# A change to a kernel

A Trainium2 kernel in raw Bass. Each change is traced through the code before it is run; then its result is given, and at the end why.

## The inputs

From the reference program:

~~~python
D_MODEL = 1024
BATCH = 1
SEQ = 1024
DEPTH = 1
HEAD_DIM = 64
ATTN_WIDTH = 3 * D_MODEL // 4
N_ATTN_HEADS = ATTN_WIDTH // HEAD_DIM
CONV_WIDTH = D_MODEL - ATTN_WIDTH
MIX_WIDTH = ATTN_WIDTH + CONV_WIDTH
IN_WIDTH = 4 * ATTN_WIDTH + 4 * CONV_WIDTH
CONV_K = 3
DILATED_PATTERNS = ((128, 1), (512, 4), (2048, 16))
BLOCK = 128
ROPE_THETA = 10000.0
NORM_EPS = 1e-6
N_MEM = 256
EPS = 1e-6
MLSTM_HEADS = 4
MLSTM_HEAD_DIM = D_MODEL // MLSTM_HEADS
MLSTM_DIM = MLSTM_HEADS * MLSTM_HEAD_DIM
MLSTM_CHUNK = 128
CONV_WIDTH_2 = 4
SGU_GROUPS = 8
SGU_GROUP_DIM = D_MODEL // SGU_GROUPS
SGU_DIM = SGU_GROUPS * SGU_GROUP_DIM
SGU_CHUNK = 128
N_BRANCH = 2
IN_WIDTHS = (2 * MLSTM_DIM, MLSTM_DIM, MLSTM_DIM, MLSTM_HEADS, MLSTM_HEADS, SGU_DIM, SGU_DIM, N_BRANCH * D_MODEL)
IN_DIM = sum(IN_WIDTHS)
SPLIT_POINTS = tuple(int(s) for s in np.cumsum(IN_WIDTHS)[:-1])
XATTN_HEADS = 4
XATTN_HEAD_DIM = D_MODEL // XATTN_HEADS
XATTN_DIM = XATTN_HEADS * XATTN_HEAD_DIM
def setup_inputs(seed=0):
    out = dict(first_inputs(seed))
    for name, value in second_inputs(seed + 1).items():
        if name != "x":
            out[name + "_2"] = value
    return out
def setup_inputs(seed=0):
    import zlib
    import numpy as np
    out = dict(_drawn_inputs(seed))
    spreads = {}
    factors = {'norm_post_g': 4.059,
     'norm_mix_g_2': 3.753,
     'b_gate_2': 8.0,
     'conv_b_2': 49.031,
     'mh_norm_g_2': 6.629,
     'sgu_norm_g_2': 8.0,
     'b_s_2': 5.117,
     'norm_x_g_2': 8.0,
     'norm_mem_g_2': 8.0,
     'norm_moe_g_2': 3.042,
     'b_rg_2': 34.19,
     'b_re_2': 19.67,
     'norm_f_g_2': 7.917}
    for name, (base, spread) in spreads.items():
        noise = np.random.default_rng([zlib.crc32(name.encode()), seed]).standard_normal(out[name].shape)
        drawn = base * np.exp(spread * noise) if base else spread * noise
        out[name] = __import__('jax').numpy.asarray(drawn.astype(out[name].dtype))
    for name, factor in factors.items():
        out[name] = (out[name] * factor).astype(out[name].dtype)
    return out
~~~

## The kernel

This version passes the check below. Parts that the changes do not touch are left out, as marked.

~~~python
from contextlib import ExitStack
import numpy as np
import concourse.bass as bass
from concourse import mybir
F32 = mybir.dt.float32
F32R = mybir.dt.float32r
I32 = mybir.dt.int32
U32 = mybir.dt.uint32
ALU = mybir.AluOpType
ACT = mybir.ActivationFunctionType
AX = mybir.AxisListType.X
P = 128
D = 1024
S = 1024
KC = D // P
# ... lines 16 to 51 left out
    inv = np.float32(10000.0) ** (-np.arange(32, dtype=np.float32) * np.float32(2.0) / np.float32(64))
    ang = np.arange(S, dtype=np.float32)[:, None] * inv[None, :].astype(np.float32)
    c["cos"][:] = np.cos(ang).reshape(NT, P, 32).transpose(1, 0, 2).reshape(P, -1)
    c["sin"][:] = np.sin(ang).reshape(NT, P, 32).transpose(1, 0, 2).reshape(P, -1)
    d = p[:, None] + (S - P) - np.arange(S)[None, :]
    n = sum(((d >= 0) & (d <= w) & (d % r == 0)).astype(np.float32) for w, r in ((128, 1), (512, 4), (2048, 16)))
    c["logc"][:] = np.where(n > 0, np.log(np.maximum(n, 1)) / np.float32(SCALE), NEG)
    return np.ascontiguousarray(np.concatenate([c[n] for n in CONST_COLS], axis=1).astype(np.float32))
class Tally:
    def __init__(self, nc, ctx, name):
        self.sem, self.n = ctx.enter_context(nc.semaphore(name)), 0
    def inc(self, ins, by=1):
        ins.then_inc(self.sem, by)
        self.n += by
        return self.n
class Core:
    def __init__(self, nc, io, ctx):
        self.nc, self.io, self.ctx, self.in_use = nc, io, ctx, []
        self.small = ctx.enter_context(nc.sbuf_tensor("const_small", [P, CONST_AT["cos"]], F32))
        self.const_in, self.const_rest = (ctx.enter_context(nc.semaphore(n)) for n in ("const_in", "const_rest"))
        self.dve_chain = Tally(nc, ctx, "dve_chain")
        self.act_chain = Tally(nc, ctx, "act_chain")
        self.pool_chain = Tally(nc, ctx, "pool_chain")
    def sem(self, name):
        self.in_use.append(self.nc.alloc_semaphore(name=name))
        return self.in_use[-1]
    def retire_semaphores(self, keep=()):
        kept = {id(x) for x in keep}
        self.nc.clear_and_free_semaphores([x for x in self.in_use if id(x) not in kept])
        self.in_use = [x for x in self.in_use if id(x) in kept]
        self.nc.all_engine_barrier()
    def const(self, name):
        return self.small[:, CONST_AT[name]:CONST_AT[name] + CONST_COLS[name]]
    def const_dram(self, name):
        return self.io["consts"][:, CONST_AT[name]:CONST_AT[name] + CONST_COLS[name]]
    def vstep(self, dve, ins):
        dve.wait_ge(self.dve_chain.sem, self.dve_chain.inc(ins))
    def astep(self, act, ins):
        act.wait_ge(self.act_chain.sem, self.act_chain.inc(ins))
    def gstep(self, pool, ins):
        pool.wait_ge(self.pool_chain.sem, self.pool_chain.inc(ins))
class Split:
    def __init__(self, nc, stack, name, shape, side=None):
        self.hi = stack.enter_context(nc.sbuf_tensor(f"{name}_hi", shape, F32R, side=side))
        self.lo = stack.enter_context(nc.sbuf_tensor(f"{name}_lo", shape, F32R, side=side))
class Weights:
    def __init__(self, c, stack, tag, sources, groups, R=12, pre=KC, first=None, side=None):
        nc, tag = c.nc, f"{tag}_w"
        self.c, self.tag, self.sources, self.groups, self.R, self.pre = c, tag, sources, groups, R, pre
        self.n_first = first or R
        self.raw = c.raw
        self.hi1 = stack.enter_context(nc.sbuf_tensor(f"{tag}_hi", [P, self.n_first, BANK], F32R, side=side))
        self.lo1 = stack.enter_context(nc.sbuf_tensor(f"{tag}_lo", [P, self.n_first, BANK], F32R, side=side))
        self.raw_in = [c.sem(f"{tag}_raw_in{b}") for b in range(2)]
        self.hi_done, self.lo_done = c.sem(f"{tag}_hi_done"), c.sem(f"{tag}_lo_done")
        self.chunk_used = c.sem(f"{tag}_chunk_used")
        self.done, self.freed = c.sem(f"{tag}_done"), c.sem(f"{tag}_freed")
        self.sems = self.raw_in + [self.hi_done, self.lo_done, self.chunk_used, self.done, self.freed]
        self.landed, total = [], [0, 0]
        for q in range(2 * len(sources)):
            total[q % 2] += 16 * len(sources[q // 2][0])
            self.landed.append(total[q % 2])
        self.first = {i: min((g for g, x in enumerate(groups) if x[0] == i), default=0) for i in range(len(sources))}
        self.last = {i: max((g for g, x in enumerate(groups) if x[0] == i), default=0) for i in range(len(sources))}
        self.n_chunks = KC * len(sources)
    def extend(self, stack):
        nc, n = self.c.nc, self.R - self.n_first
        self.hi2 = stack.enter_context(nc.sbuf_tensor(f"{self.tag}_hi_rest", [P, n, BANK], F32R))
        self.lo2 = stack.enter_context(nc.sbuf_tensor(f"{self.tag}_lo_rest", [P, n, BANK], F32R))
    def hi(self, n):
        slot = n % self.R
        return self.hi1[:, slot, :] if slot < self.n_first else self.hi2[:, slot - self.n_first, :]
    def lo(self, n):
        slot = n % self.R
        return self.lo1[:, slot, :] if slot < self.n_first else self.lo2[:, slot - self.n_first, :]
    def part(self, i0, i1):
# ... lines 128 to 134 stand in the diff
        for q in range(q0, 2 * len(self.sources) if q1 is None else q1):
            pieces, w = self.sources[q // 2]
            if q >= 2:
                sp.wait_ge(self.lo_done, 4 * (q - 1))
            at, k0 = 0, KC // 2 * (q % 2)
            for src in pieces:
                wide = src.shape[-1]
                sp.dma_start(self.half(q, w)[:, :, at:at + wide], src[:, k0:k0 + KC // 2, :]
                             ).then_inc(self.raw_in[q % 2], 16)
                at += wide
    def round_hi(self, engine, emit, n):
        w = self.sources[n // KC][1]
        q = n // (KC // 2)
        engine.wait_ge(self.raw_in[q % 2], self.landed[q])
        if n >= self.R:
            i, k = divmod(n - self.R, KC)
            if k == KC - 1:
                engine.wait_ge(self.done, self.last[i] + 1)
            else:
                engine.wait_ge(self.chunk_used, (KC - 1) * i + k + 1)
        emit(self.hi(n)[:, 0:w], self.half(q, w)[:, n % (KC // 2), :]).then_inc(self.hi_done, 1)
    def take_lo(self, engine, emit, n):
        w = self.sources[n // KC][1]
        engine.wait_ge(self.hi_done, n + 1)
        emit(self.lo(n)[:, 0:w], self.half(n // (KC // 2), w)[:, n % (KC // 2), :],
             self.hi(n)[:, 0:w].bitcast(F32), ALU.subtract).then_inc(self.lo_done, 1)
    def prepare(self, pool, n0=0, n1=None):
# ... lines 162 to 169 stand in the diff
            return
        i = self.groups[g][0]
        spare = min(KC, self.R - KC)
        copy = lambda out, in_: self.c.nc.scalar.activation(out, in_, ACT.Copy)
        if g == 0:
            for n in range(self.pre, KC):
                self.round_hi(act, copy, n)
        if i + 1 < len(self.sources):
            for first, lo, hi in ((self.first[i] == g, 0, spare), (self.last[i] == g, spare, KC)):
                if first:
                    for n in range(KC * (i + 1) + lo, KC * (i + 1) + hi):
                        if n >= self.pre:
                            self.round_hi(act, copy, n)
def by_rows(w, a, b):
    return w.rearrange("(p k) n -> p k n", k=KC)[:, :, a:b]
def by_chunks(w, a, b):
    return w.rearrange("(k p) n -> p k n", p=P)[:, :, a:b]
def products(pe, out, stationary, moving, start, stop):
    (a, b), (x, y) = stationary, moving
    pe.matmul(out, a, x, start=start, stop=False)
    pe.matmul(out, a, y, start=False, stop=False)
    return pe.matmul(out, b, x, start=False, stop=stop)
class Banks:
    N = 4
    def __init__(self, c, stack, tag):
        self.c, self.tag = c, tag
        self.two = [stack.enter_context(c.nc.psum_tensor(f"{tag}_ps", [P, 2, BANK], F32)), None]
    def extend(self, stack):
        self.two[1] = stack.enter_context(self.c.nc.psum_tensor(f"{self.tag}_ps_rest", [P, 2, BANK], F32))
    def __call__(self, g):
        return self.two[g % 4 // 2][:, g % 2, :]
def run_ahead(pe, weights, hT, banks, steps):
    for g, k in steps:
        i, kind, a, w, t = weights.groups[g]
        if g == weights.first[i]:
            pe.wait_ge(weights.lo_done, KC * i + k + 1)
        w_hi, w_lo = weights.hi(KC * i + k), weights.lo(KC * i + k)
        if kind == "rows":
            tok, col = slice(t * P, (t + 1) * P), slice(a, a + w)
            products(pe, banks(g)[:, 0:w], (hT.hi[:, k, tok], hT.lo[:, k, tok]), (w_hi[:, col], w_lo[:, col]), k == 0, False)
        else:
            tok, col = slice(t * w, (t + 1) * w), slice(a, a + P)
            products(pe, banks(g)[:, 0:w], (w_hi[:, col], w_lo[:, col]), (hT.hi[:, k, tok], hT.lo[:, k, tok]), k == 0, False)
def matmul_groups(pe, weights, hT, ps, n_banks, span=None, begun=0):
    for g in span or range(len(weights.groups)):
        i, kind, a, w, t = weights.groups[g]
        if g >= n_banks:
            pe.wait_ge(weights.freed, g - n_banks + 1)
        x = hT(i) if callable(hT) else hT
        bank = ps(g) if callable(ps) else ps[:, g % n_banks, :]
        for k in range(weights.pre if g < begun else 0, KC):
            n = KC * i + k
            if g == weights.first[i]:
                pe.wait_ge(weights.lo_done, n + 1)
            w_hi, w_lo = weights.hi(n), weights.lo(n)
            if kind == "rows":
                tok, col = slice(t * P, (t + 1) * P), slice(a, a + w)
                acts = (x.hi[:, k, tok], x.lo[:, k, tok])
                ins = products(pe, bank[:, 0:w], acts, (w_hi[:, col], w_lo[:, col]),
                               k == 0, k == KC - 1)
            else:
                tok, col = slice(t * w, (t + 1) * w), slice(a, a + P)
                acts = (x.hi[:, k, tok], x.lo[:, k, tok])
                ins = products(pe, bank[:, 0:w], (w_hi[:, col], w_lo[:, col]), acts,
                               k == 0, k == KC - 1)
            if g == weights.last[i] and k < KC - 1:
                ins.then_inc(weights.chunk_used, 1)
        ins.then_inc(weights.done, 1)
        yield g
def first_weights(c, stack):
    w = c.io["w_in"]
    qk_cols, v_at, g_at, c_at = 2 * AW, 2 * AW, 3 * AW, 4 * AW
    sources, groups, at = [], [], {}
    for i in range(qk_cols // BANK):
        sources.append(([by_rows(w, i * BANK, (i + 1) * BANK)], BANK))
        groups += [(i, "rows", 0, BANK, t) for t in range(NT)]
    at["v"] = len(groups)
# ... lines 247 to 263 left out
    weights = Weights(c, stack, "p1", sources, groups, R=11, pre=0)
    weights.at = at
# ... lines 266 to 291 left out
def project_first(c, weights, hT, q_dram, k_dram, v_dram, mixT, heads):
# ... lines 293 to 299 left out
    with ExitStack() as s:
# ... lines 301 to 329 left out
        with nc.Block() as block:
# ... lines 331 to 355 left out
            def _(pool):
# ... lines 357 to 363 left out
                pool.wait_ge(weights.lo_done, KC)
                weights.take_los(pool, (KC, weights.n_chunks))
# ... lines 366 to 393 left out
            def _(dve):
                def take_lo(g):
                    dve.wait_ge(rot_hi, g + 1)
                    if g >= 2:
                        dve.wait_ge(lo_out[g % 2], 32 * (g // 2))
                    nc.vector.tensor_tensor(qk_lo[:, g % 2, :, :], pt[:, g % 2, :].rearrange("p (j n) -> p j n", j=4),
                                            qk_hi[:, g % 2, :, :].bitcast(F32), ALU.subtract).then_inc(rot_lo, 1)
# ... lines 401 to 437 left out
                for n in range(KC):
                    weights.take_lo(dve, nc.vector.tensor_tensor, n)
                take_low_rows(1)
                for t in range(2, NT):
# ... lines 442 to 448 left out
                    if t >= 3:
                        take_lo(t - 3)
                take_low_rows(NT - 1)
                for g in range(NT - 2, n_qk):
                    rotate(g)
                    take_lo(g - 1)
                take_lo(n_qk - 1)
# ... lines 456 to 559 left out
def attention(c, heads, q_dram, k_dram, v_dram, mixT, next_weights):
# ... lines 561 to 598 left out
    with ExitStack() as s:
# ... lines 600 to 635 left out
        with nc.Block() as block:
# ... lines 637 to 738 left out
            def _(dve):
# ... lines 740 to 752 left out
                def take_lo(n):
                    g, j = group_of(n)
                    at = first_column(g, j)
                    dve.wait_ge(hi_kept, n + 1)
                    m = turn_at["block", n]
                    nc.vector.tensor_tensor(pT_lo[:, n % 4, at:], ps_t[:, m % 2, at:], pT_hi[:, n % 4, at:].bitcast(F32),
                                            ALU.subtract).then_inc(lo_kept, 1)
# ... lines 760 to 767 left out
                for kind, n in items():
                    if kind == "row":
                        maxes(n)
                    if late is not None:
                        take_lo(late)
# ... lines 773 to 816 left out
def out_weights(c, stack, tag, w):
    sources = [([by_chunks(w, n * BANK, (n + 1) * BANK)], BANK) for n in range(2)]
    return Weights(c, stack, tag, sources, [], R=2 * KC, pre=2 * KC, side="right")
def project_out(c, tag, weights, plain, cols, src, dst, gain, hT_lo=None, post_gain=None, next_weights=None, keep=None,
# ... lines 821 to 823 left out
    with ExitStack() as s:
# ... lines 825 to 851 left out
        with nc.Block() as block:
            @block.sync
            def _(sp):
# ... lines 855 to 860 left out
                for t in range(NT):
# ... lines 862 to 871 left out
                    if t == 1:
                        if next_weights:
                            sp.wait_ge(weights.lo_done, 2 * KC)
# ... lines 875 to 890 left out
            def _(pool):
                for t in range(NT):
# ... lines 893 to 896 left out
                    if next_weights and t >= 1:
                        n = next_weights.pre
                        next_weights.prepare(pool, n * (t - 1) // (NT - 1), n * t // (NT - 1))
            @block.tensor
            def _(pe):
# ... lines 902 to 916 left out
                pe.wait_ge(weights.lo_done, 2 * KC)
# ... lines 918 to 975 left out
            def _(dve):
                def take_lo(t):
                    dve.wait_ge(h_hi, t + 1)
                    nc.vector.tensor_tensor(tile(hT_lo, t), pt[:, :].rearrange("p (k n) -> p k n", k=KC),
                                            tile(cols, t).bitcast(F32), ALU.subtract).then_inc(h_lo, 1)
# ... lines 981 to 996 left out
                for t in range(NT):
# ... lines 998 to 1006 left out
                    if t >= 1 and not router:
                        take_lo(t - 1)
                    scale(t)
                if not router:
                    take_lo(NT - 1)
# ... lines 1012 to 1017 left out
def mixer_weights(c, stack):
# ... lines 1019 to 1036 left out
    return Weights(c, stack, "p2", sources, groups, pre=6, first=6)
SGU_PANELS, GATE_PANELS, QKV_PANELS = (0, 6), (6, 10), (10, 16)
def spatial_gate(c, weights, hT, ps, yb_dram, y_out):
    nc, io = c.nc, c.io
    groups = weights.groups
    span, halves, chunks = weights.part(*SGU_PANELS)
    per = len(span) // 3
    NB = 4
    yb_t = yb_dram.rearrange("(t p) d -> t p d", p=P)
    with ExitStack() as s:
        sv = s.enter_context(nc.sbuf_tensor("sgu_v", [P, NT, D], F32))
        gb = s.enter_context(nc.sbuf_tensor("sgu_gate", [P, NB, BANK], F32))
        gbias = s.enter_context(nc.sbuf_tensor("sgu_gate_bias", [P, D], F32))
        gain = s.enter_context(nc.sbuf_tensor("sgu_gain", [P, D], F32))
        sq = s.enter_context(nc.sbuf_tensor("sgu_sq", [P, D], F32))
        ws = s.enter_context(nc.sbuf_tensor("sgu_ws", [P, 8, P], F32))
        bs = s.enter_context(nc.sbuf_tensor("sgu_bs", [P, 8], F32))
        ss = s.enter_context(nc.sbuf_tensor("sgu_ss", [P, 2 * NT], F32))
        eps = s.enter_context(nc.sbuf_tensor("sgu_eps", [P, 1], F32))
        pm = s.enter_context(nc.psum_tensor("sgu_pm", [P, 4, BANK], F32))
        done, freed = weights.done, weights.freed
        small_in = c.sem("sgu_small_in")
        eps_ready, ws_ready, v_ready = c.sem("sgu_eps_ready"), c.sem("sgu_ws_ready"), c.sem("sgu_v_ready")
        rms_ready, gated = c.sem("sgu_rms"), c.sem("sgu_gated")
        gate_ready, mixed, mix_kept = c.sem("sgu_gate_ready"), c.sem("sgu_mixed"), c.sem("sgu_mix_kept")
        with nc.Block() as block:
            @block.sync
            def _(sp):
                weights.load(sp, *halves)
                for t in range(NT):
                    sp.wait_ge(gated, per + NT + t + 1)
                    sp.dma_start(yb_t[t], sv[:, t, :]).then_inc(y_out, 16)
            @block.gpsimd
            def _(pool):
                pool.dma_start(gain[:, :], io["sgu_norm_g_2"].partition_broadcast(P)).then_inc(small_in, 16)
                pool.dma_start(gbias[:, :], io["b_gate_2"][D:2 * D].partition_broadcast(P)).then_inc(small_in, 16)
                pool.dma_start(ws[:, :, :], io["w_s_T"].rearrange("g s t -> s g t")).then_inc(small_in, 16)
                with nc.allow_non_contiguous_dma(reason="1024 biases, once"):
                    pool.dma_start(bs[:, :].unsqueeze(2), io["b_s_2"].rearrange("g (t o) -> t g o", o=1)
                                   ).then_inc(small_in, 16)
                weights.take_los(pool, chunks)
            @block.tensor
            def _(pe):
                for g in matmul_groups(pe, weights, hT, ps, NB, range(span.start, span.stop + 1), 2):
                    if g == per + NB - 1:
                        pe.wait_ge(ws_ready, 1)
                        pe.wait_ge(v_ready, NT)
                        for n in range(16):
                            sg, half = divmod(n, 2)
                            if n >= 4:
                                pe.wait_ge(mix_kept, n - 3)
                            pe.matmul(pm[:, n % 4, :].rearrange("p (c d) -> p c d", c=4), ws[:, sg, :],
                                      sv[:, 4 * half:4 * half + 4, sg * P:(sg + 1) * P], start=True, stop=True
                                      ).then_inc(mixed, 1)
            @block.scalar
            def _(act):
                act.wait_ge(eps_ready, 1)
                weights.before(act, 0)
                for g in span:
                    i, kind, a, wd, t = groups[g]
                    n = i % 2
                    if g + 1 < span.stop:
                        weights.before(act, g + 1)
                    if g >= per + NB and g < 2 * per:
                        act.wait_ge(gated, g - NB - per + 1)
                    if g < 2 * per:
                        act.wait_ge(done, g + 1)
                        dst = sv[:, t, n * BANK:(n + 1) * BANK] if g < per else gb[:, g % NB, :]
                        nc.scalar.activation(dst, ps(g), ACT.Gelu_apprx_tanh).then_inc(freed, 1)
                    else:
                        act.wait_ge(freed, g + 1)
                        nc.scalar.activation(gb[:, g % NB, :], gb[:, g % NB, :], ACT.Sigmoid).then_inc(gate_ready, 1)
                    if g < per and n == 1:
                        act.wait_ge(freed, g + 1)
                        c.astep(act, nc.scalar.activation(sq[:, :], sv[:, t, :], ACT.Square,
                                                          accum_out=ss[:, t:t + 1]))
                    if g == per - 1:
                        nc.scalar.activation(ss[:, NT:], ss[:, 0:NT], ACT.Sqrt, scale=1.0 / D,
# ... lines 1115 to 1120 stand in the diff
                                        ALU.mult).then_inc(ws_ready, 1)
                dve.wait_ge(rms_ready, 1)
                c.vstep(dve, nc.vector.reciprocal(ss[:, 0:NT], ss[:, NT:]))
                for t in range(NT):
                    nc.vector.scalar_tensor_tensor(sv[:, t, :], sv[:, t, :], ss[:, t:t + 1], gain[:, :],
                                                   ALU.mult, ALU.mult).then_inc(v_ready, 1)
                for n in range(16):
                    sg, half = divmod(n, 2)
                    dve.wait_ge(mixed, n + 1)
                    nc.vector.tensor_scalar(sv[:, 4 * half:4 * half + 4, sg * P:(sg + 1) * P],
                                            pm[:, n % 4, :].rearrange("p (c d) -> p c d", c=4), bs[:, sg:sg + 1],
                                            None, ALU.add).then_inc(mix_kept, 1)
                dve.wait_ge(mix_kept, 16)
                for g in range(per, 3 * per + 1):
                    if 2 * per <= g < 3 * per:
                        n = groups[g][0] % 2
                        dve.wait_ge(done, g + 1)
                        dve.wait_ge(gated, g - per - NB + 1)
                        dve.wait_ge(freed, g)
                        nc.vector.tensor_tensor(gb[:, g % NB, :], ps(g), gbias[:, n * BANK:(n + 1) * BANK],
                                                ALU.add).then_inc(freed, 1)
                    if g > per:
                        i, kind, a, wd, t = groups[g - 1]
                        n = i % 2
                        if g - 1 < 2 * per:
                            dve.wait_ge(freed, g)
                        else:
                            dve.wait_ge(gate_ready, g - 2 * per)
                        y = sv[:, t, n * BANK:(n + 1) * BANK]
                        if g > 2 * per:
                            dve.wait_ge(gated, g - 2 * per)
                        nc.vector.tensor_tensor(y, y, gb[:, (g - 1) % NB, :], ALU.mult).then_inc(gated, 1)
def output_gate(c, weights, hT, ps, og_dram, y_out, out):
    nc, io = c.nc, c.io
    groups = weights.groups
    span, halves, chunks = weights.part(*GATE_PANELS)
    NB = 4
    og_t = og_dram.rearrange("(t p) d -> t p d", p=P)
    with ExitStack() as s:
        og = s.enter_context(nc.sbuf_tensor("og", [P, NT, D], F32))
        ga = s.enter_context(nc.sbuf_tensor("og_gate", [P, NB, BANK], F32))
        gbias = s.enter_context(nc.sbuf_tensor("og_bias", [P, D], F32))
        gain = s.enter_context(nc.sbuf_tensor("og_gain", [P, D], F32))
        done, freed = weights.done, weights.freed
        bias_in, gate_ready, gated = c.sem("og_bias_in"), c.sem("og_gate_ready"), c.sem("og_gated")
        with nc.Block() as block:
            @block.sync
            def _(sp):
                sp.dma_start(gbias[:, :], io["b_gate_2"][0:D].partition_broadcast(P)).then_inc(bias_in, 16)
                sp.dma_start(gain[:, :], io["mh_norm_g_2"].partition_broadcast(P)).then_inc(bias_in, 16)
                weights.load(sp, *halves)
                for t in range(NT):
                    sp.wait_ge(gated, NT + t + 1)
                    sp.dma_start(og_t[t], og[:, t, :]).then_inc(out, 16)
            @block.gpsimd
            def _(pool):
                weights.take_los(pool, chunks)
            @block.tensor
            def _(pe):
                for g in matmul_groups(pe, weights, hT, ps, NB, range(span.start + 1, span.stop + 1)):
                    pass
            @block.scalar
            def _(act):
                gates = 0
                weights.before(act, span.start)
                act.wait_ge(y_out, 16 * NT)
                for g in span:
                    i, kind, a, wd, t = groups[g]
                    if g + 1 < span.stop:
                        weights.before(act, g + 1)
                    if (i - GATE_PANELS[0]) % 2 == 0:
                        act.wait_ge(done, g + 1)
                        act.wait_ge(freed, g)
                        n = (i - GATE_PANELS[0]) // 2
                        nc.scalar.activation(og[:, t, n * BANK:(n + 1) * BANK], ps(g),
                                             ACT.Sigmoid).then_inc(freed, 1)
                    else:
# ... lines 1198 to 1221 left out
def project_qkv(c, weights, hT, ps, qk_dram, v_dram, maxima, carry, cols, decay, og_out):
# ... lines 1223 to 1227 left out
    g0 = span.start
    n_q, n_v = g0 + NT, g0 + NT + 2 * NSUB
    v_rows = v_dram.rearrange("(t p) d -> t p d", p=P)
    with ExitStack() as s:
# ... lines 1232 to 1253 left out
        with nc.Block() as block:
# ... lines 1255 to 1258 left out
            def _(pool):
# ... lines 1260 to 1278 left out
                weights.take_los(pool, chunks_)
            @block.tensor
            def _(pe):
                for g in matmul_groups(pe, weights, hT, ps, NB, range(g0 + 1, span.stop)):
                    if g == g0 + 2:
# ... lines 1284 to 1301 left out
            def _(act):
# ... lines 1303 to 1308 left out
                def row_step(g):
                    if g == g0 + 4:
                        act.wait_ge(absd, 1)
                        nc.scalar.activation(rows[:, R_T, :], rows[:, R_T, :], ACT.Exp, scale=-1.0).then_inc(expd, 1)
                    if g == g0 + 5:
# ... lines 1314 to 1321 left out
                weights.before(act, g0)
# ... lines 1323 to 1410 left out
def mlstm(c, qk_dram, v_dram, maxima, carry, cols, decay, og_dram, yb_dram, mT, next_weights):
# ... lines 1412 to 1414 left out
    with ExitStack() as s:
# ... lines 1416 to 1447 left out
        with nc.Block() as block:
# ... lines 1449 to 1468 left out
            def _(pool):
# ... lines 1470 to 1473 left out
                for t in range(NT):
# ... lines 1475 to 1485 left out
                    upto = next_weights.pre * (t + 1) // NT
# ... lines 1487 to 1644 left out
                def keys(t):
                    act.wait_ge(k_turned, t + 1)
                    if t >= 1:
                        act.wait_ge(c_done, MH * t)
                    for h in range(MH):
                        ins = nc.scalar.activation(kn[:, h * MD:(h + 1) * MD], p_t[:, h * MD:(h + 1) * MD],
                                                   ACT.Copy, scale=cols[:, t, C_WS, h:h + 1])
                    ins.then_inc(kn_ready, 1)
                def scale_rows(t):
                    act.wait_ge(rstd_ready, t + 1)
                    for h in range(MH):
                        rows = hh[:, t % 2, h * MD:(h + 1) * MD]
                        ins = nc.scalar.activation(rows, rows, ACT.Copy, scale=ss[:, 2, h:h + 1])
                    ins.then_inc(rows_scaled, 1)
                def keep_mixed(t):
                    act.wait_ge(m_turned, t + 1)
                    nc.scalar.activation(mT[:, :, t * P:(t + 1) * P], p_t[:, :].rearrange("p (k n) -> p k n", k=KC),
                                         ACT.Copy).then_inc(m_kept, 1)
                load_chunk(act, 0, KC, 2 * KC)
                act.wait_ge(start, 1)
                exps(0)
                keys(0)
                for t in range(NT):
                    if t + 1 < NT:
                        exps(t + 1)
                    if t >= 1:
                        keys(t)
                        scale_rows(t - 1)
                    for h in range(MH):
                        act.wait_ge(h_ready, MH * t + h + 1)
                        if h == 0 and t >= 1:
                            act.wait_ge(rms_ready, t)
                        c.astep(act, nc.scalar.activation(sq[:, :], hh[:, t % 2, h * MD:(h + 1) * MD], ACT.Square,
                                                          accum_out=ss[:, 0, h:h + 1]))
                    if t >= 1:
                        act.wait_ge(rstd_ready, t)
                    nc.scalar.activation(ss[:, 1, :], ss[:, 0, :], ACT.Sqrt, scale=1.0 / MD, bias=eps[:, :]
                                         ).then_inc(rms_ready, 1)
                    if t >= 1:
                        keep_mixed(t - 1)
                keep_mixed(NT - 1)
def memory_weights(c, stack):
    wq, wkv = c.io["w_xq_2"], c.io["w_xkv_2"]
    sources, groups = [], []
    for n in range(D // BANK):
        groups += [(len(sources), "cols", (pair + sub) * P, BANK, half)
                   for pair in range(0, BANK // P, 2) for half in range(2) for sub in range(2)]
        sources.append(([by_rows(wq, n * BANK, (n + 1) * BANK)], BANK))
    for n in range(D // BANK):
        groups += [(len(sources), "cols", sub * P, NMEM, 0) for sub in range(BANK // P)]
        sources.append(([by_rows(wkv, n * BANK, (n + 1) * BANK)], BANK))
    for n in range(D // BANK):
        groups += [(len(sources), "rows", 0, BANK, t) for t in range(NMEM // P)]
        sources.append(([by_rows(wkv, D + n * BANK, D + (n + 1) * BANK)], BANK))
    return Weights(c, stack, "p3", sources, groups, pre=4, first=4)
def memory_projections(c, weights, hT, ps, q_dram, qT, kT, v):
    nc, io = c.nc, c.io
    groups = weights.groups
    n_q = sum(1 for g in groups if g[0] < 2)
    mem_t = io["mem_2"].rearrange("(t p) d -> t p d", p=P)
    NB, TM = 4, NMEM // P
    with ExitStack() as s:
        mnT = Split(nc, s, "mnT", [P, KC, NMEM])
        qs = s.enter_context(nc.sbuf_tensor("xp_q", [P, NB, BANK], F32))
        x = s.enter_context(nc.sbuf_tensor("nm_x", [P, TM, D], F32))
        xs = s.enter_context(nc.sbuf_tensor("nm_xs", [P, TM, D], F32))
        junk = s.enter_context(nc.sbuf_tensor("nm_junk", [P, D], F32))
        gain = s.enter_context(nc.sbuf_tensor("nm_g", [P, D], F32))
        ss = s.enter_context(nc.sbuf_tensor("nm_ss", [P, 3, TM], F32))
        eps = s.enter_context(nc.sbuf_tensor("nm_eps", [P, 1], F32))
        pt = s.enter_context(nc.psum_tensor("nm_ps", [P, TM, D], F32))
        done, freed = weights.done, weights.freed
        q_out, q_in = [c.sem(f"xp_q_out{b}") for b in range(NB)], c.sem("xp_q_in")
        x_in, eps_ready, rms_ready, scaled = c.sem("nm_x_in"), c.sem("nm_eps"), c.sem("nm_rms"), c.sem("nm_scaled")
        turned, rounded, rest = c.sem("nm_turned"), c.sem("nm_rounded"), c.sem("nm_rest")
        def memory_tile(t):
            return slice(t * P, (t + 1) * P)
# ... lines 1722 to 1728 stand in the diff
                    sp.dma_start(x[:, t, :], mem_t[t]).then_inc(x_in, 16)
                sp.dma_start(gain[:, :], io["norm_mem_g_2"].partition_broadcast(P)).then_inc(x_in, 16)
                weights.load(sp, 2)
                sp.wait_ge(done, n_q)
                for b in range(NB):
                    sp.wait_ge(q_out[b], 16 * n_q // NB)
                for j in range(KC):
                    sp.dma_start(qT[:, j, :], q_dram[j]).then_inc(q_in, 16)
                sp.wait_ge(q_in, 16 * KC)
            @block.tensor
            def _(pe):
                for g in matmul_groups(pe, weights, lambda i: mnT if i >= 2 else hT, ps, NB, begun=2):
                    if g in (3, 5):
                        t = (g - 3) // 2
                        pe.wait_ge(scaled, t + 1)
                        for k in range(KC):
                            ins = pe.transpose(pt[:, t, k * P:(k + 1) * P], xs[:, t, k::KC], c.const("ident"))
                        ins.then_inc(turned, 1)
                    if g == n_q - 1:
                        pe.wait_ge(rest, TM)
            @block.scalar
            def _(act):
                weights.before(act, 0)
                act.wait_ge(eps_ready, 1)
                act.wait_ge(x_in, 16 * (TM + 1))
                for g, (i, kind, a, wd, t) in enumerate(groups):
                    if g in (0, 2):
                        u = g // 2
                        c.astep(act, nc.scalar.activation(junk[:, :], x[:, u, :], ACT.Square, accum_out=ss[:, 0, u:u + 1]))
                        nc.scalar.activation(ss[:, 1, u:u + 1], ss[:, 0, u:u + 1], ACT.Sqrt, scale=1.0 / D,
                                             bias=eps[:, :]).then_inc(rms_ready, 1)
                    if g in (5, 7):
                        u = (g - 5) // 2
                        act.wait_ge(turned, u + 1)
                        nc.scalar.activation(mnT.hi[:, :, memory_tile(u)], pt[:, u, :].rearrange("p (k n) -> p k n", k=KC),
                                             ACT.Copy).then_inc(rounded, 1)
                    weights.before(act, g + 1)
                    act.wait_ge(done, g + 1)
                    panel = i % 2
                    if i < 2:
                        if g >= NB:
                            act.wait_ge(q_out[g % NB], 16 * (g // NB))
                        out = qs[:, g % NB, :]
                    elif i < 4:
                        out = kT[:, 4 * panel + a // P, :]
                    else:
                        out = v[:, t, panel * BANK:(panel + 1) * BANK]
                    nc.scalar.activation(out, ps(g)[:, 0:wd], ACT.Copy).then_inc(freed, 1)
                    if i < 2:
                        act.wait_ge(freed, g + 1)
                        act.dma_start(q_dram[4 * panel + a // P, :, t * BANK:(t + 1) * BANK], out).then_inc(q_out[g % NB], 16)
# ... lines 1780 to 1785 stand in the diff
                    c.vstep(dve, nc.vector.reciprocal(ss[:, 2, t:t + 1], ss[:, 1, t:t + 1]))
                    nc.vector.scalar_tensor_tensor(xs[:, t, :], x[:, t, :], ss[:, 2, t:t + 1], gain[:, :],
                                                   ALU.mult, ALU.mult).then_inc(scaled, 1)
                for t in range(TM):
                    dve.wait_ge(rounded, t + 1)
                    nc.vector.tensor_tensor(mnT.lo[:, :, memory_tile(t)], pt[:, t, :].rearrange("p (k n) -> p k n", k=KC),
                                            mnT.hi[:, :, memory_tile(t)].bitcast(F32), ALU.subtract).then_inc(rest, 1)
def memory_attention(c, qT, kT, v, oT, next_weights):
    nc = c.nc
    steps = [(h, half, t) for h in range(4) for half in range(2) for t in range(4)]
    N, R = len(steps), MD ** -0.5
    with ExitStack() as s:
        pr = s.enter_context(nc.sbuf_tensor("xa_p", [P, 3, NMEM], F32))
        pT = s.enter_context(nc.sbuf_tensor("xa_pT", [P, 2, 2, BANK], F32))
        mx = s.enter_context(nc.sbuf_tensor("xa_max", [P, 4, N], F32))
        ps = s.enter_context(nc.psum_tensor("xa_ps", [P, 3, BANK], F32))
        pt = s.enter_context(nc.psum_tensor("xa_pt", [P, 2, BANK], F32))
        po = s.enter_context(nc.psum_tensor("xa_po", [P, 2, BANK], F32))
        scored, maxed, expd, normed = (c.sem(f"xa_{n}") for n in ("scored", "maxed", "expd", "normed"))
        turned, kept, summed, out_kept = (c.sem(f"xa_{n}") for n in ("turned", "kept", "summed", "out_kept"))
        with nc.Block() as block:
            @block.sync
            def _(sp):
                next_weights.load(sp)
            @block.gpsimd
            def _(pool):
                next_weights.prepare(pool)
            @block.tensor
            def _(pe):
                def scores(i):
                    h, half, t = steps[i]
                    if i >= 3:
                        pe.wait_ge(expd, i - 2)
                    at = (4 * half + t) * P
                    for k in range(2):
                        ins = pe.matmul(ps[:, i % 3, 0:NMEM], qT[:, 2 * h + k, at:at + P], kT[:, 2 * h + k, :],
                                        start=(k == 0), stop=(k == 1))
                    ins.then_inc(scored, 1)
                def turn(i):
                    pe.wait_ge(normed, i + 1)
                    if i >= 2:
                        pe.wait_ge(kept, i - 1)
                    for m in range(2):
                        ins = pe.transpose(pt[:, i % 2, m * P:(m + 1) * P], pr[:, i % 3, m * P:(m + 1) * P], c.const("ident"))
                    ins.then_inc(turned, 1)
                def values(q):
                    pe.wait_ge(kept, 4 * (q + 1))
                    h = q // 2
                    for e in range(2):
                        n = 2 * q + e
                        if n >= 2:
                            pe.wait_ge(out_kept, n - 1)
                        for m in range(2):
                            ins = pe.matmul(po[:, n % 2, :], v[:, m, (2 * h + e) * P:(2 * h + e + 1) * P],
                                            pT[:, q % 2, m, :], start=(m == 0), stop=(m == 1))
                        ins.then_inc(summed, 1)
                for i in range(N + 4):
                    if i < N:
                        scores(i)
                    if 2 <= i <= N + 1:
                        turn(i - 2)
                    if i >= 7 and i % 4 == 3:
                        values((i - 7) // 4)
            @block.vector
            def _(dve):
                for i in range(N + 1):
                    if i < N:
                        dve.wait_ge(scored, i + 1)
                        c.vstep(dve, nc.vector.tensor_reduce(mx[:, 0, i:i + 1], ps[:, i % 3, 0:NMEM], AX, ALU.max))
                        nc.vector.tensor_scalar(mx[:, 1, i:i + 1], mx[:, 0, i:i + 1], -R, None, ALU.mult
                                                ).then_inc(maxed, 1)
                    if i >= 1:
                        n = i - 1
                        dve.wait_ge(expd, n + 1)
                        c.vstep(dve, nc.vector.reciprocal(mx[:, 3, n:n + 1], mx[:, 2, n:n + 1]))
                        nc.vector.tensor_scalar(pr[:, n % 3, :], pr[:, n % 3, :], mx[:, 3, n:n + 1], None, ALU.mult
# ... lines 1862 to 1896 left out
def route(c, expert_weights, pl, bias, gates, slot_token, slot_row, extra_expert, n_rest, xg):
    nc = c.nc
    NR = NG + NE
    with ExitStack() as s:
# ... lines 1901 to 1924 left out
        pre, expd, chosen, cleared = c.sem("rt_pre"), c.sem("rt_expd"), c.sem("rt_chosen"), c.sem("rt_cleared")
# ... lines 1926 to 1948 left out
        def route_act(act):
            act.wait_ge(pre, 1)
            nc.scalar.activation(e4[:, :, :], e4[:, :, :], ACT.Exp).then_inc(expd, 1)
            act.wait_ge(pre, 2)
            nc.scalar.activation(v2[:, :], v2[:, :], ACT.Exp).then_inc(expd, 1)
        def route_dve(dve):
# ... lines 1955 to 1968 left out
            V.tensor_tensor(e4[:, :, :], lg[:, :, 0:NG], bc(gm[:, :], NG), ALU.subtract).then_inc(pre, 1)
# ... lines 1970 to 1978 left out
            V.tensor_tensor(v2[:, :], v2[:, :], v1[:, :], ALU.subtract).then_inc(pre, 1)
# ... lines 1980 to 2080 left out
def experts(c, weights, xn, y_rows, slot_token, slot_row, n_rest, xg, x3, tail, gates, out, routing):
# ... lines 2082 to 2108 left out
    with ExitStack() as s:
# ... lines 2110 to 2146 left out
        with nc.Block() as block:
# ... lines 2148 to 2339 left out
            def _(dve):
                route_dve(dve)
                def take_lo(n):
                    m, b, half = pieces[n]
                    dve.wait_ge(hi_done, n + 1)
                    nc.vector.tensor_tensor(w_lo[:, n % RING, :], raw_half(n), w_hi[:, n % RING, :].bitcast(F32),
                                            ALU.subtract).then_inc(down_lo if m == "w2" else up_lo, 1)
# ... lines 2347 to 2358 left out
                take_lo(0)
                take_lo(1)
                keep_x(0)
                take_lo(2)
                for n, m, b, half in steps():
                    if n is not None and n + 3 in pieces:
                        take_lo(n + 3)
# ... lines 2366 to 2441 left out
def build(nc, io):
# ... lines 2443 to 2452 left out
    with ExitStack() as ctx:
# ... lines 2454 to 2459 left out
        with ExitStack() as late:
            with ExitStack() as front:
# ... lines 2462 to 2465 left out
                with ExitStack() as left:
                    with ExitStack() as s:
# ... lines 2468 to 2478 left out
                        steps = [(g, k) for g in range(2) for k in range(mixer.pre)]
# ... lines 2480 to 2494 left out
                with ExitStack() as left:
                    with rows, ExitStack() as s:
# ... lines 2497 to 2502 left out
                        steps = [(g, k) for g in range(2) for k in range(memory.pre)]
# ... lines 2504 to 2541 left out
~~~

## The check

Each version is built for the chip and then run in the instruction-level simulator with its race detector on. The run must end, and the outputs must be finite and agree with the reference within bounds. A version can fail by a data race, a semaphore race, a deadlock, NaN or inf, wrong values, a read of memory that it has not written, or a refusal by the build. The simulator fills memory that was never written with NaN and refuses most reads of bytes that still belong to an earlier tile.

## Change 1, to the kernel above

~~~diff
--- before.py
+++ after.py
@@ -128,7 +128,7 @@
         end = min(i1 + 1, len(self.sources))
         g0 = self.first[i0]
         g1 = self.last[i1 - 1] + 1
-        return range(g0, g1), (2 * (i0 + 1), 2 * end), (self.pre if i0 == 0 else KC * (i0 + 1), KC * end)
+        return range(g0, g1), (2 * (i0 + 1), 2 * end), (KC if i0 == 0 else KC * (i0 + 1), KC * end)
     def half(self, q, w):
         return self.raw[:, q % 2, 0:KC // 2 * w].rearrange("p (k n) -> p k n", n=w)
     def load(self, sp, q0=0, q1=None):
@@ -162,8 +162,13 @@
         for n in range(n0, self.pre if n1 is None else n1):
             self.round_hi(pool, self.c.nc.gpsimd.tensor_copy, n)
             self.take_lo(pool, self.c.nc.gpsimd.tensor_tensor, n)
-    def take_los(self, pool, chunks=None):
-        for n in range(*(chunks or (self.pre, self.n_chunks))):
+    def take_first_los(self, dve):
+        for n in range(self.pre, KC):
+            self.take_lo(dve, self.c.nc.vector.tensor_tensor, n)
+    def take_los(self, pool, chunks):
+        if chunks[0] == KC:
+            pool.wait_ge(self.lo_done, KC)
+        for n in range(*chunks):
             self.take_lo(pool, self.c.nc.gpsimd.tensor_tensor, n)
     def before(self, act, g):
         if g >= len(self.groups):
@@ -1115,6 +1120,7 @@
                                              bias=eps[:, :]).then_inc(rms_ready, 1)
             @block.vector
             def _(dve):
+                weights.take_first_los(dve)
                 nc.vector.memset(eps[:, :], EPS).then_inc(eps_ready, 1)
                 dve.wait_ge(small_in, 64)
                 nc.vector.tensor_tensor(ws[:, :, :], ws[:, :, :], c.const("causal").unsqueeze(1).to_broadcast([P, 8, P]),
@@ -1722,7 +1728,7 @@
         with nc.Block() as block:
             @block.gpsimd
             def _(pool):
-                weights.take_los(pool)
+                weights.take_los(pool, (KC, weights.n_chunks))
             @block.sync
             def _(sp):
                 for t in range(TM):
@@ -1780,6 +1786,7 @@
             @block.vector
             def _(dve):
                 nc.vector.memset(eps[:, :], EPS).then_inc(eps_ready, 1)
+                weights.take_first_los(dve)
                 dve.wait_ge(x_in, 16 * (TM + 1))
                 for t in range(TM):
                     dve.wait_ge(rms_ready, t + 1)
~~~

### Trace

1. The hunks in order.
 - `part`: the chunk range for `i0 == 0` starts at `KC` instead of `self.pre`.
 - `take_first_los(dve)` is new: it calls `take_lo` on the Vector engine for chunks `pre` to `KC - 1`. It reads `raw` and `hi`, writes `lo`, waits on `hi_done` and increments `lo_done`.
 - `take_los`: `chunks` becomes mandatory, and a wait `lo_done >= KC` is added when the range starts at `KC`.
 - `spatial_gate`, Vector block: `weights.take_first_los(dve)` is placed before the `eps` memset that increments `eps_ready`.
 - `memory_projections`, Pool block: the range is passed as `(KC, weights.n_chunks)`.
 - `memory_projections`, Vector block: `take_first_los(dve)` is placed after the `eps` memset.

2. Is every chunk still taken exactly once? `KC = D // P = 8`. The mixer weights have `pre=6, first=6`. `prepare` on Pool takes hi and lo of chunks 0 to 5 by default. In `project_out` the slices run `n * (t - 1) // (NT - 1)` to `n * t // (NT - 1)` with n = 6, and at t = NT - 1 they end at 6. Previously Pool took the lo of chunk 6 onward in `spatial_gate`. Now the Vector engine takes 6 and 7, and Pool starts at 8: with `SGU_PANELS = (0, 6)`, `end = min(7, ...)`, so the range is 8 to 56 given at least seven sources. `GATE_PANELS = (6, 10)` has `i0 = 6`, so its chunks start at 8 * 7 = 56, as before. The memory weights have `pre=4`: Vector takes 4 to 7, Pool takes 8 to 47 (six sources). No gap and no overlap appears.

3. Are the counts on `lo_done` still ordered? PE waits `lo_done >= n + 1` and needs that count to mean chunks 0 to n. Within the phase, Vector produces increments 7 and 8 for the mixer, and Pool could produce a ninth only after its new `pool.wait_ge(self.lo_done, KC)`. So two engines never have increments pending together here: Pool's start after both of Vector's have landed. For the memory weights, Vector produces 5 to 8 and Pool waits for 8. `chunks[0] == KC` holds for `(8, 56)` and `(8, 48)` and not for `(56, ...)`. The counts close.

4. Are the new Vector operands legal? `nc.vector.tensor_tensor` receives the `lo` slot as output, a `raw` half, and `hi(n)` bitcast to F32. All three are SBUF, all start at partition 0, and the same form already runs on Vector in `project_first` (`weights.take_lo(dve, nc.vector.tensor_tensor, n)`). The Trainium skill's Vector page warns of a hang where two SBUF inputs start in different quadrants; here both start in quadrant 0. `hi(6)` has slot 6, at or beyond `n_first = 6`, so it lies in `hi2`, which `extend` allocates; the removed Pool use addressed the same slots.

5. What does the first new Vector instruction in `spatial_gate` wait for? `take_first_los` runs n = 6 first. `take_lo` begins with `engine.wait_ge(self.hi_done, n + 1)`, so it waits `hi_done >= 7`. Who supplies the seventh increment? `hi_done` is incremented only in `round_hi`. `prepare` covers n = 0 to 5, giving 6. The remaining caller is `before`: at `g == 0` it runs `for n in range(self.pre, KC): self.round_hi(act, copy, n)`, giving 7 and 8 from the Scalar engine.

6. When does the Scalar engine reach that call? The Scalar block of `spatial_gate` opens with:
 `act.wait_ge(eps_ready, 1)`
 `weights.before(act, 0)`
 So the rounding of chunk 6 lies behind `eps_ready >= 1`. `eps_ready` is a fresh semaphore, `c.sem("sgu_eps_ready")`, and its one increment is `nc.vector.memset(eps[:, :], EPS).then_inc(eps_ready, 1)`. After the change that memset stands on Vector after `weights.take_first_los(dve)`.

7. Does anything break the circle? Vector holds at `hi_done >= 7` with the value at 6. Scalar holds at `eps_ready >= 1` with the value at 0. Could Vector issue the memset past the blocked wait? The Trainium skill's PSUM page states that the Scalar and Vector queues are strict FIFO, and the wait precedes the memset in program order, so the memset stays behind. Could Pool round chunk 6? Its block issues four DMAs and then `take_los`, which calls only `take_lo`, and now first waits `lo_done >= 8`; `lo_done` is at 6. Sync issues `weights.load(sp, *halves)` from half 2: that needs `lo_done >= 4 * (q - 1)`, which is 4 for q = 2 and passes, and 8 for q = 3, which blocks. Loads never touch `hi_done`. PE's first group needs `lo_done >= 7` for k = 6. Could an earlier phase have rounded chunk 6 on Scalar? The only printed call of `before` at group 0 for these weights is the one in `spatial_gate`. Parts of `project_out` and `build` are left out, but a prior rounding would make this call round chunks 6 and 7 a second time, raising `hi_done` past what `take_lo` counts on, so the printed code fixes the call here. The circle is complete and holds on every schedule.

8. Does `memory_projections` share it? There the Scalar block calls `weights.before(act, 0)` first and waits `eps_ready` afterwards, and Vector's memset comes before `take_first_los`. Scalar's `round_hi` for n = 4 to 7 waits only on `raw_in[q % 2]` for q = 1, since n < R = 12. Vector waits 5 to 8 on `hi_done` and gets them. Pool's wait for `lo_done >= 8` then passes. Later Vector work waits on `x_in`, `rms_ready` and then `rounded`, none of which depends on the chunks that Pool takes here. This place runs through.

9. Weighing. Coverage, counts, operands and the memory phase all close. The new line in `spatial_gate` places Vector's wait for a Scalar rounding ahead of the memset that Scalar awaits before rounding. The wait cycle does not depend on timing, and no data race or wrong value is reached ahead of it on the printed lines. The forecast is a deadlock at the start of `spatial_gate`.

Verdict before the run: it deadlocks (chance of passing: 3 in 100).

### Result

The version deadlocked.

~~~text
DeadlockException: Deadlock detected!
simulate(): machine quiescent with 52 timeline(s) still parked — deadlock:
  core 0 I-7437: parked on SemWait { wait: SyncWait { sync_type: semaphore, id: 164, ant_name: Some("p2_w_lo_done"), wait_mode: sem_ge_imm, wait_value: Some(8), wait_reg: None }, receive_overhead_ns: 0 }
  core 0 I-7481: parked on SemWait { wait: SyncWait { sync_type: semaphore, id: 164, ant_name: Some("p2_w_lo_done"), wait_mode: sem_ge_imm, wait_value: Some(8), wait_reg: None }, receive_overhead_ns: 8 }
  core 0 I-7580: parked on SemWait { wait: SyncWait { sync_type: semaphore, id: 164, ant_name: Some("p2_w_lo_done"), wait_mode: sem_ge_imm, wait_value: Some(7), wait_reg: None }, receive_overhead_ns: 29 }
~~~

## Why change 1 failed

Another version passed the same check. Against the failing version:

~~~diff
--- before.py
+++ after.py
@@ -1120,8 +1120,8 @@
                                              bias=eps[:, :]).then_inc(rms_ready, 1)
             @block.vector
             def _(dve):
+                nc.vector.memset(eps[:, :], EPS).then_inc(eps_ready, 1)
                 weights.take_first_los(dve)
-                nc.vector.memset(eps[:, :], EPS).then_inc(eps_ready, 1)
                 dve.wait_ge(small_in, 64)
                 nc.vector.tensor_tensor(ws[:, :, :], ws[:, :, :], c.const("causal").unsqueeze(1).to_broadcast([P, 8, P]),
                                         ALU.mult).then_inc(ws_ready, 1)
~~~

In `spatial_gate` the failing version runs `weights.take_first_los(dve)` ahead of `nc.vector.memset(eps[:, :], EPS).then_inc(eps_ready, 1)`. The first `take_lo` has n = 6 and waits `hi_done >= 7`. Pool's `prepare` rounded chunks 0 to 5, so the count stands at 6. The seventh increment is due from `round_hi` in `weights.before(act, 0)`, which stands behind `act.wait_ge(eps_ready, 1)`. Scalar thus waits for the memset, and the memset waits behind Vector's wait for Scalar.

The message shows the consequences on `p2_w_lo_done`, which stays at 6. One wait for 7 fits PE's `pe.wait_ge(weights.lo_done, n + 1)` at chunk 6. The two waits for 8 fit Pool's new `pool.wait_ge(self.lo_done, KC)` and the load's `4 * (q - 1)` at q = 3; which id is which is likely, not printed. The Vector and Scalar waits themselves are not among the three lines printed.

The rule comes from the code's semaphores and from the Trainium skill's PSUM page, which calls the Scalar and Vector queues strict FIFO. The repair puts the memset before `take_first_los`, so `eps_ready` rises first; that cures the cycle. A chip would hang too (not run): no increment could ever arrive.

The trace in hindsight. Steps 5 to 7 decided it: `hi_done` at 6, Vector waiting for 7, Scalar held on `eps_ready`. The waits for 7 and 8 on `p2_w_lo_done` match step 7's values for PE, Pool and the load. Step 7 rested in part on left-out lines of `project_out` and `build` for an earlier rounding of chunk 6; the result settles that none came in time. Steps 2 to 4 and 8, on coverage, counts, operands and the memory phase, are borne out by the repaired version, which keeps those changes and passes.

To carry over. When work that waits on another engine is inserted at the head of an engine's block, check whether an increment now standing behind it is one that the other engine awaits before producing what the new work needs.
